# A change to a kernel

A Trainium2 kernel in raw Bass. Each change is traced through the code before it is run; then its result is given, and at the end why.

## The inputs

From the reference program:

~~~python
D_MODEL = 1024
BATCH = 1
SEQ = 512
DEPTH = 2
DEC_BATCH = 8
DEC_SEQ = 8
PAST_LEN = 256
PAGE_SIZE = 128
N_A = DEPTH // 2
N_B = DEPTH - N_A
CONV_W = 31
N_HEADS = 16
N_KV = 4
GROUP = N_HEADS // N_KV
HEAD_DIM = D_MODEL // N_HEADS
KV_W = N_KV * HEAD_DIM
Q_W = N_HEADS * HEAD_DIM
L_CMP = 32
STRIDE = 16
CMP_R = L_CMP // STRIDE
CMP_HID = 2 * HEAD_DIM
L_SEL = 64
TOP_N = 16
WINDOW = 512
Q_BLK = 128
D_FF = (8 * D_MODEL + 3 * 256 - 1) // (3 * 256) * 256
N_MOD = 6 * DEPTH + 4
EPS = 1e-6
FORCE = 1e3
NEG = -1e30
kernel_name = 'yoco_conformer_nsa_decoder_step'
~~~

The reference program's inputs, by name, type and shape:

~~~text
x_prompt: float32 [1, 512, 1024]
x_sample: float32 [8, 8, 1024]
cache_kv: float32 [20, 128, 4, 4, 64]
page_table: int32 [8, 2]
state_win: float32 [8, 256, 2, 4, 64]
state_conv: float32 [1, 8, 30, 1024]
c_prompt: float32 [1, 1024]
c_sample: float32 [8, 1024]
w_ada: float32 [1024, 16384]
b_ada: float32 [16384]
norm_g: float32 [2, 2, 1024]
conv_w_pw1: float32 [1, 1024, 2048]
conv_b_pw1: float32 [1, 2048]
conv_w_dw: float32 [1, 31, 1024]
conv_b_dw: float32 [1, 1024]
conv_ln_g: float32 [1, 1024]
conv_ln_b: float32 [1, 1024]
conv_w_pw2: float32 [1, 1024, 1024]
ffn_w_up: float32 [2, 1024, 5632]
ffn_w_down: float32 [2, 2816, 1024]
kv_norm_g: float32 [1024]
w_kv: float32 [1024, 1536]
w_cmp1: float32 [2, 32, 64, 128]
w_cmp2: float32 [2, 128, 64]
pe_cmp: float32 [2, 32, 64]
nsa_w_in: float32 [1, 1024, 1072]
nsa_w_o: float32 [1, 1024, 1024]
final_norm_g: float32 [1024]
~~~

## The kernel

This version passes the check below. Parts that the changes do not touch are left out, as marked.

~~~python
from contextlib import ExitStack
import concourse.bass as bass
from concourse import mybir
F32 = mybir.dt.float32
F32R = mybir.dt.float32r
I32 = mybir.dt.int32
ACT = mybir.ActivationFunctionType
ALU = mybir.AluOpType
AX = mybir.AxisListType
P = 128
D = 1024
DC = D // P
# ... lines 13 to 15 left out
T = TP + TS
# ... lines 17 to 32 left out
SLOPES = [2.0 ** (-8.0 * (h + 1) / NH) for h in range(NH)]
R_NG, R_B1, R_BDW, R_LNG, R_LNB, R_KVG, R_FING, R_PE, R_END = 0, 32, 48, 56, 64, 72, 80, 88, 120
NORMS = [(R_NG, 0, 1), (R_NG + 8, 3, 4), (R_KVG, 12, 13), (R_NG + 16, 6, 7), (R_NG + 24, 9, 10), (R_FING, 14, 15)]
GATES = [2, 5, 5, 8, 11, 11]
HALF_NORM = [1, 2, 4, 5]
HALF_RES = [0, 2, 3, 5]
UNITS = []
for _j in range(DC):
    UNITS += [("pw1", 0, DC, _j * P, P), ("pw1", 0, DC, D + _j * P, P)]
U_PW2 = len(UNITS)
UNITS += [("pw2", 0, DC, _m * P, P) for _m in range(DC)]
CONV_AT = {2 * j + 4: j for j in range(DC - 2)}
ROWS_AT = {2 * j + 2: j for j in range(DC - 1)}
def _ffn_units(layer):
    out = []
    for hf in range(2):
        for p in range(FHC):
            out += [(f"up{layer}", 0, DC, hf * FH + p * P, P), (f"up{layer}", 0, DC, FF + hf * FH + p * P, P)]
        out += [(f"down{layer}", hf * FH, FHC, m * P, P) for m in range(DC)]
    return out
U_FFN = [len(UNITS), 0]
UNITS += _ffn_units(0)
U_KV = len(UNITS)
UNITS += [("kv", 0, DC, _m * P, P) for _m in range(12)]
U_IN = len(UNITS)
UNITS += [("in", 0, DC, _m * P, P) for _m in range(DC)] + [("in", 0, DC, D, 3 * NH)]
U_WO = len(UNITS)
UNITS += [("wo", 0, DC, _m * P, P) for _m in range(DC)]
U_FFN[1] = len(UNITS)
UNITS += _ffn_units(1)
NU = len(UNITS)
F_UNITS = 2 * FHC + DC
STEPS = (CW + 3) // 4
RING = 3
LOOP_PAIRS = 3
LOOPS = FHC // LOOP_PAIRS
assert 2 * LOOP_PAIRS % RING == 0
STRIP = 512
N_STRIP = 16 * D // STRIP
STRIPS_FIRST = 4
ROW_BUF = [0, 1, 2, 3, 4, 5, 6]
ROW_BANK = [0, 1, 2, 0, 1, 2, 2]
# ... lines 75 to 83 stand in the diff
SMP_FRONT = [2, 6, 7, 9, 10, 11, 12, 13]
SMP_BACK = [3, 8, 8, 10, 12, 12, 14, 15]
def KVI(n):
    return PROMPTS[n]
def _blocks(n):
    i = KVI(n)[1]
    return [(2, 0)] + [(br, kb) for br in range(2) for kb in range(i + 1)]
def _back(n):
    steps = len(_blocks(n))
    out = []
    for x_ in range(0, steps, 2):
        out += [("turn", n, y) for y in range(x_, min(x_ + 2, steps))]
        if x_:
            out += [("prod", n, x_ - 2), ("prod", n, x_ - 1)]
    return out + [("prod", n, steps - 1)]
def _attention_plan():
    plan, items = [], []
    def put(m):
        plan.append(m)
        if m[0] == "s_prod" or m[0] == "prod" and m[2] == len(_blocks(m[1])) - 1:
            items.append(("sample" if m[0] == "s_prod" else "prompt", m[1]))
            plan.append(("out", len(items) - 1, 0))
    for j in range(len(PROMPTS) + 1):
        more = j < len(PROMPTS)
        new = [("score", j, a) for a in range(4)] + [("cmp", j, 0)] if more else []
        old = _back(j - 1) if j else [("s_gates", 0, 0), ("p_gates", 0, 0)] + [("vc", h, 0) for h in range(4)]
        seq = new[:1]
        for k in range(1, len(new)):
            seq += old[:1] + new[k:k + 1]
            old = old[1:]
        smp = []
        for b in range(NB):
            if SMP_BACK[b] == j:
                smp += [("s_turn", b, 0), ("s_turn", b, 1), ("s_prod", b, 0), ("s_oturn", b, 0)]
        for b in range(NB):
            if SMP_FRONT[b] == j:
                smp += [("s_keys", b, 0), ("s_keys", b, 1), ("s_score", b, 0), ("s_weigh", b, 0)]
        rest, n_old, n_smp = [], 0, 0
        while n_old < len(old) or n_smp < len(smp):
            if n_smp < len(smp) and (n_smp * max(len(old), 1) < n_old * len(smp) or n_old == len(old)):
                rest.append(smp[n_smp])
                n_smp += 1
# ... lines 126 to 139 left out
assert TURN[("s_gates", 0, 0)] % 2 == 0 and TURN[("p_gates", 0, 0)] % 2 == 1
# ... lines 141 to 146 left out
assert min(WO_AT) > SPLIT_WO
KV_SLOT = {4: 0, 5: 1, 8: 2, 9: 3, 0: 4, 1: 5, 2: 6, 3: 7, 6: 8, 7: 9, 10: 10, 11: 11}
def build(nc, a, o, c):
    ctx = ExitStack()
    with ctx:
# ... lines 152 to 172 left out
        Hh = at("Hh", [P, DC, T], rH, F32R)
        Hl = at("Hl", [P, DC, T], rH + DC * T * 4, F32R)
# ... lines 175 to 183 left out
        assert DC * (CW - 1 + TP) + DC * NB * (CW - 1 + NT) + DC * T <= 2 * FHC * T
        us4 = at("us4", [P, 4, (CW - 1 + NT) * NB], rF + (DC * (CW - 1 + TP) + DC * NB * (CW - 1 + NT) + DC * T) * 4)
        assert (DC * (CW - 1 + TP) + DC * NB * (CW - 1 + NT) + DC * T + 4 * NB * (CW - 1 + NT)) <= 2 * FHC * T
# ... lines 187 to 198 left out
        assert off + 2496 + 1920 <= rF + 2 * FHC * T * 4
        rR = region(RING * FHC * P * 4)
        raw = at("raw", [P, RING, FHC, P], rR)
        PTs = at("PTs", [P, 7, P], rR)
        Ps = at("Ps", [P, 2, 2, NKS], rR + FHC * P * 4)
        rW = region(2 * RING * FHC * P * 4)
        wh = at("wh", [P, RING, FHC, P], rW, F32R)
        wl = at("wl", [P, RING, FHC, P], rW + RING * FHC * P * 4, F32R)
        tabs = at("tabs", [P, NB, NKS], rW)
        KT = at("KT", [P, 2, 2, 2, P], rW + 26624)
        assert NB * NKS * 4 <= 10240 and 26624 + 4096 <= 2 * RING * FHC * P * 4
        mods = place("mods", [P, 16 * DC, 1 + NB])
        rA = region(RING_ADA * 4 * STRIP * 4)
        ada = at("ada", [P, RING_ADA, 4, STRIP], rA)
# ... lines 213 to 227 left out
        assert o3 + 1312 <= rA + RING_ADA * 4 * STRIP * 4
# ... lines 229 to 280 left out
        assert base[0] <= nc.sbuf_usable_end, (base[0], nc.sbuf_usable_end)
        ps = ctx.enter_context(nc.psum_tensor("ps", [P, 8, 512], F32))
        def tile(u, w=P):
            s = 2 * (u % RING)
# ... lines 285 to 291 left out
        def end_unit(g):
            return [U_PW2, U_FFN[0] + F_UNITS + 2 * FHC, U_WO, U_FFN[1] + F_UNITS + 2 * FHC][g] + DC - 2
        def row_of(s_):
            return ada_rows[s_ >= STRIPS_FIRST + 2][:, s_ % 4, :]
# ... lines 296 to 302 left out
        raw_in = [S(f"raw_in{i}") for i in range(RING)]
# ... lines 304 to 306 left out
        ada_used, ada_row, ada_tr, ada_ev = S("ada_used"), S("ada_row"), S("ada_tr"), S("ada_ev")
# ... lines 308 to 313 left out
        def load_unit(sp, u, shift=0):
            name, r0, K, c0, w = UNITS[u]
            slot = u % RING
            src = W[name][r0:r0 + K * P, :].rearrange("(c p) n -> p c n", p=P)
            sp.dma_start(raw[:, slot, 0:K, 0:w], src[:, :, bass.ds(c0 + shift, w)]).then_inc(raw_in[slot], 16)
        def load_ada(sp, n):
            if n >= RING_ADA:
                sp.wait_ge(ada_used, n - RING_ADA + 1)
            c0, k0 = ORDER[n // 2] * STRIP, n % 2 * 4
            sp.dma_start(ada[:, n % RING_ADA], wada[:, k0:k0 + 4, c0:c0 + STRIP]).then_inc(ada_in[n % RING_ADA], 16)
# ... lines 324 to 337 left out
                   8: [("hidden", 1)]}
        CMP_END = {2: [("bias", 0)], 3: [("turn", 1)], 4: [("turn", 3)], 5: [("keys", 0)], 6: [("turn", 5)],
                   7: [("turn", 7)], 8: [("keys", 1)], 9: [("pairs", 0)], 11: [("prompt", 0)]}
        RT_PLAN = {0: [], 1: [0], 2: [1, 2], 3: [3, 4], 4: [5, 6], 5: [7, 8], 6: [9, 10, 11], 7: [12, 13, 14]}
        def turned(eng, m):
            j = TURN[m]
            eng.wait_ge(S("pt_act") if j % 2 else S("pt_dve"), j // 2 + 1)
        def smp_done(eng):
            for par in range(2):
                mine = [b for b in range(NB) if TURN[("s_oturn", b, 0)] % 2 == par]
                if mine:
                    turned(eng, ("s_oturn", mine[-1], 0))
        block = ctx.enter_context(nc.Block())
        @block.sync
        def _(sp):
            sp.dma_start(ident[:], c["ident"]).then_inc(S("id_in"), 16)
            n_ada = 0
            def strips(n):
                nonlocal n_ada
                while n_ada < min(n, 2 * N_STRIP):
                    load_ada(sp, n_ada)
                    n_ada += 1
            u_next = 0
            def unit():
                nonlocal u_next
                if u_next >= RING:
                    sp.wait_ge(lo_ready, u_next - RING + 1)
                load_unit(sp, u_next)
                u_next += 1
            strips(4)
            unit()
            unit()
            strips(8)
            unit()
            strips(9)
            unit()
            strips(11)
            unit()
            strips(12)
            unit()
            strips(2 * (STRIPS_FIRST + STRIPS_AHEAD) + RING_ADA)
            for u in range(2, U_PW2):
# ... lines 380 to 386 stand in the diff
                while u_next < to:
# ... lines 388 to 397 stand in the diff
                    for b in range(NB):
                        if b < 2:
                            sp.wait_ge(tile_done, U_WO)
                        elif b == 2:
                            sp.wait_ge(S("gs_dve"), 2)
                            sp.wait_ge(S("pt_pe"), TURN[("p_gates", 0, 0)] + 1)
                        else:
                            sp.wait_ge(S("s_pv"), b - 2)
                        for pg in range(NPG):
                            page = sp.value_load(pgt[0:1, b * NPG + pg:b * NPG + pg + 1], min_val=0,
                                                 max_val=a["cache_kv"].shape[0] - 1)
                            n = PG // 2
                            sp.dma_start(Cs[b % 3][pg * n:(pg + 1) * n],
                                         page_rows[bass.ds(page, 1), :, :, 512:1024].rearrange("n q e f -> (n q) e f"))\
                                .then_inc(S(f"s_in{b % 3}"), 16)
                        sp.dma_start(Cw[b % 3][:], win_rows[b]).then_inc(S(f"s_in{b % 3}"), 16)
                    sp.wait_ge(S("s_pv"), NB)
                    plain(U_WO + RING)
                for hf in range(2):
                    u0 = U_FFN[layer] + hf * F_UNITS
                    plain(u0)
                    n = 2 * LOOP_PAIRS
                    with sp.Fori(0, LOOPS) as i:
                        for k in range(n):
                            sp.wait_ge(lo_ready, i * n + (u0 + k - RING + 1))
                            load_unit(sp, u0 + k, shift=i * (LOOP_PAIRS * P))
                    u_next = u0 + LOOPS * n
                    plain(u0 + F_UNITS)
            plain(NU)
        @block.gpsimd
        def _(pool):
            def load_rows(bk):
                if bk < 4:
                    src = a["x_prompt"][0, bk * P:(bk + 1) * P, :]
                elif bk == 4:
                    src = a["x_sample"].rearrange("b t d -> (b t) d")
                else:
                    src = a["state_conv"].rearrange("l b t d -> (l b t) d")[120 * (bk - 5):120 * (bk - 4), :]
                pool.dma_start(rows_in(bk), src).then_inc(S(f"xi_in{ROW_BUF[bk]}"), 16)
            for bk in range(5):
                load_rows(bk)
            wd = a["conv_w_dw"].rearrange("a w (c p) -> (a w c) p", p=P)
# ... lines 440 to 457 left out
            pool.wait_ge(ada_used, 2 * STRIPS_FIRST - 1)
            for bk in range(5, 7):
                load_rows(bk)
            pool.wait_ge(tile_done, U_PW2)
# ... lines 462 to 466 left out
            pool.wait_ge(tile_done, U_PW2 + 1)
            pool.wait_ge(ada_ev, 16 * DC)
# ... lines 469 to 550 left out
        def _(act):
            A = nc.scalar.activation
            def split_hi(u, ub=None):
# ... lines 554 to 556 left out
                if ub is None:
                    act.wait_ge(raw_in[u % RING], 16 * (u // RING + 1))
                    if u >= RING:
                        act.wait_ge(tile_done, u - RING + 1)
                else:
                    i, n = ub
                    act.wait_ge(raw_in[u % RING], i * (16 * n // RING) + 16 * (u // RING + 1))
                    act.wait_ge(tile_done, i * n + (u - RING + 1))
                A(wh[:, u % RING, 0:K, 0:w], raw[:, u % RING, 0:K, 0:w], ACT.Copy).then_inc(hi_ready, 1)
            def strip_out(s_, turned):
                if s_ is not None:
                    act.wait_ge(ada_used, 2 * s_ + 2)
                    if s_ >= 4:
                        act.wait_ge(ada_tr, s_ - 3)
                    A(row_of(s_), strip_bank(s_), ACT.Copy).then_inc(ada_row, 1)
                if turned is not None:
                    act.wait_ge(ada_tr, turned + 1)
                    for k in range(4):
                        q = 4 * ORDER[turned] + k
                        A(mods[:, q, :], ps[:, 7, 32 * k:32 * k + 9], ACT.Identity, bias=badaT[:, q:q + 1]).then_inc(ada_ev, 1)
# ... lines 577 to 595 left out
            def hi_half(g, h, cc):
# ... lines 597 to 599 left out
                dst = Hh if k < 5 else xf
                A(dst[:, cc, h * HT:h * HT + n], t2[:, cc % 2, h * HT:h * HT + n], ACT.Identity,
                  bias=mods[:, NORMS[k][1] * DC + cc, 0:1]).then_inc(S("n_hi"), 1)
            def end_stage(g):
# ... lines 604 to 625 left out
                else:
                    act.wait_ge(S("n_s"), 3 * g + 3)
                    A(Hh[:, :, TP:T], fs[:], ACT.Copy).then_inc(S("n_hi"), 1)
                for cc in range(DC):
                    hi_half(g, 1, cc)
            def norm3_hi():
# ... lines 632 to 634 left out
                A(Hh[:, :, TP:T], fs[:], ACT.Copy).then_inc(S("n3_hi"), 1)
                for cc in range(DC):
# ... lines 637 to 639 left out
                    A(Hh[:, cc, 0:TP], t2[:, cc % 2, 0:TP], ACT.Identity,
# ... lines 641 to 676 left out
            strip_out(0, None)
            square0(4, DC)
            strip_out(1, None)
            split_hi(0)
            act.wait_ge(S("vec_dve"), 3)
            strip_out(None, 0)
            split_hi(1)
            root0()
            strip_out(None, 1)
            strip_out(2, None)
            strip_out(None, 2)
            def norm0_smp(q):
                act.wait_ge(S("n0_s"), 3 * q + 3)
                A(Hh[:, 4 * q:4 * q + 4, TP:T], fs[:, 4 * q:4 * q + 4], ACT.Copy).then_inc(S("n0_hi"), 1)
            def norm0_hi(cc):
                act.wait_ge(S("n0_t"), cc + 1)
                A(Hh[:, cc, 0:TP], t2[:, cc % 2, 0:TP], ACT.Identity, bias=mods[:, cc, 0:1]).then_inc(S("n0_hi"), 1)
# ... lines 694 to 697 left out
            strip_out(3, None)
            norm0_hi(3)
            strip_out(None, 3)
# ... lines 701 to 717 left out
                          ACT.Copy).then_inc(S("us4_in"), 1)
            def sample_out(j):
                act.wait_ge(S("cs_pe"), j + 1)
                A(y[:, j, TP:T].rearrange("p (b t) -> p t b", b=NB), ps[:, conv_bank(j), 2 * P:2 * P + TS].rearrange("p (t b) -> p t b", b=NB),
                  ACT.Identity, bias=vT[:, R_BDW + j:R_BDW + j + 1]).then_inc(S("cs_ev"), 1)
            s_ = STRIPS_FIRST
            for j in range(DC):
                for k in range(2):
                    u = 2 * j + k
                    if STRIP_PLAN[u] > 1:
                        strip_out(s_, s_ - 1)
                        s_ += 1
                    if k == 1:
                        act.wait_ge(tile_done, u + 1)
                        if j >= 2:
                            act.wait_ge(tile_free, 2 * (j - 1))
                        else:
                            act.wait_ge(S("n0_lo"), 10)
                        A(halves(t2[:, j % 2, :]), tile(u), ACT.Sigmoid,
                          bias=vT[:, R_B1 + DC + j:R_B1 + DC + j + 1]).then_inc(S("sig"), 1)
                    if u == 1:
                        split_hi(3)
                        strip_out(s_, None)
                        for h in range(2):
                            block_out(6, h)
                        s_ += 1
                    if u:
                        split_hi(u + SPLIT_AHEAD)
                    if u in CONV_AT:
                        sample_out(CONV_AT[u])
                    if STRIP_PLAN[u]:
                        strip_out(s_, s_ - 1)
                        s_ += 1
                    if u in ROWS_AT:
                        sample_rows(ROWS_AT[u])
            act.wait_ge(S("up4_pad"), 1)
            act.wait_ge(tile_free, U_PW2)
            for g in range(4):
                for sh in range(4):
                    n = min(TP + 4 * STEPS - 4, CW - 1 + TP - sh)
                    A(up4[32 * sh:32 * sh + 32, g, 0:n], u_p[32 * g:32 * g + 32, DC - 1, sh:sh + n], ACT.Copy).then_inc(S("up4_in"), 1)
                if g == 1:
# ... lines 760 to 765 stand in the diff
            sample_out(DC - 1)
            act.wait_ge(S("cr_pe"), 1)
            A(stage[0:CW - 1, 0, :].rearrange("p (b f) -> p b f", b=2), ps[0:CW - 1, 0:2, :], ACT.Copy).then_inc(S("cr_ev"), 1)
            A(stage[0:TS, 1, :].rearrange("p (b f) -> p b f", b=2), ps[0:TS, 2:4, :], ACT.Copy).then_inc(S("cr_ev"), 1)
            def ln_squares(h, c0, c1):
                for cc in range(c0, c1):
                    act.wait_ge(S("ln_yc"), DC * h + cc + 1)
                    A(half(sqb[:, cc], h), half(y[:, cc], h), ACT.Square).then_inc(S("ln_sq"), 1)
            def ln_root(h):
                act.wait_ge(S("ln_ss"), h + 1)
                A(half(r, h), ps[:, 4 + h, 0:HT], ACT.Sqrt, scale=1.0 / D, bias=epst[:]).then_inc(S("ln_rms"), 1)
            def ln_hi(h):
                for cc in range(DC):
                    act.wait_ge(S("ln_t"), DC * h + cc + 1)
                    A(half(y[:, cc], h), half(t2[:, cc % 2], h), ACT.Silu, scale=vT[:, R_LNG + cc:R_LNG + cc + 1],
                      bias=vT[:, R_LNB + cc:R_LNB + cc + 1]).then_inc(S("ln_s"), 1)
                    act.wait_ge(S("ln_s"), DC * h + cc + 1)
                    A(half(Hh[:, cc], h), half(y[:, cc], h), ACT.Copy).then_inc(S("ln_hi"), 1)
            A(scrap[:], epst[:], ACT.Sqrt).then_inc(S("ln_tb"), 1)
            act.wait_ge(S("ln_pe"), DC)
            for h in range(2):
                A(half(mu, h), ps[:, 4 + h, 0:HT], ACT.Copy, scale=1.0 / D).then_inc(S("ln_mu"), 1)
            ln_squares(0, 0, DC)
# ... lines 789 to 809 stand in the diff
                    u0 = U_FFN[layer] + hf * F_UNITS
                    q0 = (2 * layer + hf) * FHC
                    for p in range(FHC):
                        ua, q = u0 + 2 * p, q0 + p
                        t = t2[:, q % 2, :]
                        act.wait_ge(tile_done, ua + 1)
                        split_hi(ua + SPLIT_AHEAD)
                        if q >= 2:
                            act.wait_ge(S("ff_lo"), q - 1)
                        A(halves(t), tile(ua), ACT.Silu).then_inc(S("ff_silu"), 1)
# ... lines 820 to 825 stand in the diff
                            square(1 + 2 * layer, m)
            end_stage(0)
            ffn(0)
            end_stage(1)
            def cmp_turn(b):
                act.wait_ge(S("ct_pe"), b + 1)
                if b == 4:
                    act.wait_ge(S("hs_pe"), 2)
                A(CPv[:, :, b % 4].rearrange("p f h n -> p h n f"),
                  ps[:, 7, :].rearrange("p (h n f) -> p h n f", h=NKV, f=8), ACT.Copy).then_inc(S("cp_act"), 1)
            def cmp_hidden(g2):
                n = 4 * NKV * NCS
                for t in range(2):
                    act.wait_ge(S("hs_pe"), 2 * g2 + t + 1)
                    if t == 0 and g2 == 1:
                        act.wait_ge(S("kc_pe"), 1)
                    dst = t2[:, 1, 0:n] if t == 0 else hv_s[:, g2 * n:(g2 + 1) * n]
                    A(dst, ps[:, 6 + t, 0:n], ACT.Silu, bias=peb[:, t:t + 1]).then_inc(S("hc"), 1)
            def cmp_bias():
                act.wait_ge(S("hp_pe"), 1)
                A(peb[:], ps[:, 6, 0:2], ACT.Copy).then_inc(S("hc"), 1)
                act.wait_ge(S("hc"), 1)
            def cmp_prompt(t):
                act.wait_ge(S("hp_pe"), 2 + t)
                A(hps[:, t, 0:G * NCP], ps[:, 6 + t, 0:G * NCP], ACT.Silu, bias=peb[:, t:t + 1]).then_inc(S("hc"), 1)
            def compress(steps):
                for what, arg in steps:
                    if what == "bias":
                        cmp_bias()
                    elif what == "turn":
                        cmp_turn(arg)
                    elif what == "hidden":
                        cmp_hidden(arg)
            for f in range(12):
                if f == 3:
                    act.wait_ge(S("n_lo"), 34)
                compress(CMP_MID.get(f, []))
                split_hi(U_KV + f + SPLIT_AHEAD)
                compress(CMP_END.get(f, []))
            def rows_out(k):
                tb, g3 = k // 3, k % 3
                n = P if tb < 4 else TS
# ... lines 868 to 971 left out
        def _(dve):
            V = nc.vector
            def split_lo(u):
# ... lines 975 to 978 left out
                V.tensor_tensor(wl[:, u % RING, 0:K, 0:w], raw[:, u % RING, 0:K, 0:w],
                                wh[:, u % RING, 0:K, 0:w].bitcast(F32), ALU.subtract).then_inc(lo_ready, 1)
            def per_seq(ap):
                return ap.unsqueeze(3).to_broadcast([P, DC, NB, NT])
            def coefficients(k, n):
                g0, sh, sc = NORMS[k]
                dve.wait_ge(ada_ev, 2 * max(4 * (sh + 1), 4 * (sc + 1)))
# ... lines 986 to 1020 left out
            def end_stage(g):
# ... lines 1022 to 1032 left out
                def low(h, cc):
                    n = HT if h == 0 else TP - HT
                    if k < 5:
                        dve.wait_ge(S("n_hi"), 17 * g + 9 * h + cc + 1)
                        V.scalar_tensor_tensor(Hl[:, cc, h * HT:h * HT + n], t2[:, cc % 2, h * HT:h * HT + n],
                                               mods[:, sh * DC + cc, 0:1], Hh[:, cc, h * HT:h * HT + n].bitcast(F32),
# ... lines 1039 to 1076 left out
                if k < 5:
                    dve.wait_ge(S("n_hi"), 17 * g + 9)
                    V.tensor_tensor(Hl[:, :, TP:T], fs[:], Hh[:, :, TP:T].bitcast(F32), ALU.subtract).then_inc(S("n_lo"), 1)
# ... lines 1080 to 1083 left out
            def norm3():
# ... lines 1085 to 1101 left out
                V.tensor_tensor(Hl[:, :, TP:T], fs[:], Hh[:, :, TP:T].bitcast(F32), ALU.subtract).then_inc(S("n3_lo"), 1)
                for cc in range(DC):
                    dve.wait_ge(S("n3_hi"), cc + 2)
                    V.scalar_tensor_tensor(Hl[:, cc, 0:TP], t2[:, cc % 2, 0:TP], mods[:, sh * DC + cc, 0:1],
                                           Hh[:, cc, 0:TP].bitcast(F32), ALU.add, ALU.subtract).then_inc(S("n3_lo"), 1)
# ... lines 1107 to 1157 left out
            def norm0(q):
                c4 = slice(4 * q, 4 * q + 4)
                dve.wait_ge(ada_ev, 8 * (q + 1))
# ... lines 1161 to 1178 left out
                def low(cc):
                    dve.wait_ge(S("n0_hi"), cc + q + 2)
                    V.scalar_tensor_tensor(Hl[:, cc, 0:TP], t2[:, cc % 2, 0:TP], mods[:, cc, 0:1],
                                           Hh[:, cc, 0:TP].bitcast(F32), ALU.add, ALU.subtract).then_inc(S("n0_lo"), 1)
# ... lines 1183 to 1185 left out
                V.tensor_tensor(Hl[:, c4, TP:T], fs[:, c4, :], Hh[:, c4, TP:T].bitcast(F32), ALU.subtract).then_inc(S("n0_lo"), 1)
# ... lines 1187 to 1251 left out
            dve.wait_ge(tile_free, U_PW2)
# ... lines 1253 to 1261 left out
                dve.wait_ge(S("ln_mu"), h + 1)
                for cc in range(DC):
                    V.tensor_tensor(half(y[:, cc], h), half(y[:, cc], h), half(mu, h), ALU.subtract).then_inc(S("ln_yc"), 1)
            def ln_t(h, cc):
                if cc >= 2:
                    dve.wait_ge(S("ln_s"), DC * h + cc - 1)
                V.tensor_tensor(half(t2[:, cc % 2], h), half(y[:, cc], h), half(r, h), ALU.mult).then_inc(S("ln_t"), 1)
            for h in range(2):
                dve.wait_ge(S("ln_rms"), h + 1)
                V.reciprocal(half(r, h), half(r, h)).then_inc(S("ln_r"), 1)
                dve.wait_ge(S("ln_r"), h + 1)
                dve.wait_ge(S("ln_yc"), 2 * DC)
                ln_t(h, 0)
                ln_t(h, 1)
                for cc in range(DC):
                    if cc + 2 < DC:
                        ln_t(h, cc + 2)
                    dve.wait_ge(S("ln_hi"), DC * h + cc + 1)
                    V.tensor_tensor(half(Hl[:, cc], h), half(y[:, cc], h), half(Hh[:, cc], h).bitcast(F32), ALU.subtract).then_inc(S("ln_lo"), 1)
            dve.wait_ge(ada_ev, 8 * 3)
            for m in range(DC - 2):
                residual(0, m, U_PW2 + m)
                split_lo(U_PW2 + m + SPLIT_AHEAD)
                add_square(0, m)
            def ffn(layer):
                for hf in range(2):
                    u0 = U_FFN[layer] + hf * F_UNITS
                    q0 = (2 * layer + hf) * FHC
                    for p in range(FHC):
                        q = q0 + p
                        split_lo(u0 + 2 * p + SPLIT_AHEAD)
                        dve.wait_ge(tile_done, u0 + 2 * p + 2)
                        dve.wait_ge(S("ff_silu"), q + 1)
                        t = halves(t2[:, q % 2, :])
                        V.tensor_tensor(t, tile(u0 + 2 * p + 1), t, ALU.mult).then_inc(tile_free, 2)
                        split_lo(u0 + 2 * p + 1 + SPLIT_AHEAD)
                        dve.wait_ge(S("ff_hi"), q + 1)
                        V.tensor_tensor(al[:, p, :], t2[:, q % 2, :], ah[:, p, :].bitcast(F32), ALU.subtract).then_inc(S("ff_lo"), 1)
                    dve.wait_ge(x_upd, DC * (1 + 3 * layer + hf))
                    for m in range(DC - 2 if hf else DC):
                        u = u0 + 2 * FHC + m
                        residual(1 + 3 * layer + hf, m, u)
# ... lines 1304 to 1310 stand in the diff
            dve.wait_ge(S("n_lo"), 34)
            def cmp_turn(b):
                dve.wait_ge(S("ct_pe"), b + 1)
                if b == 4:
                    dve.wait_ge(S("hs_pe"), 1)
                V.tensor_copy(CPk[:, :, b % 4].rearrange("p f h n -> p h n f"),
                              ps[:, 6, :].rearrange("p (h n f) -> p h n f", h=NKV, f=8)).then_inc(S("cp_dve"), 1)
            def cmp_keys(g2):
                dve.wait_ge(S("kc_pe"), g2 + 1)
                src = ps[0:64, 6, 0:4 * NKV * NCS].rearrange("p (b h n) -> p h b n", b=4, h=NKV)
                for par in range(2):
                    V.tensor_copy(kcT_s[64 * par:64 * par + 64, :, 4 * g2:4 * g2 + 4, :], src[:, par::2]).then_inc(S("kc_dve"), 1)
            def cmp_pairs():
                dve.wait_ge(S("cr_out"), 16 * (1 + NT))
                for th in range(2 * NKV):
                    for par in range(2):
                        src = kvT[64 * (th % 2):64 * (th % 2) + 64, KV_SLOT[th // 2], par:TP:2]
                        V.tensor_copy(P2[64 * par:64 * par + 64, :, th].rearrange("p f n -> p n f"),
                                      src.rearrange("p (n f) -> p n f", f=8)).then_inc(S("p2"), 1)
            def cmp_prompt_out():
                dve.wait_ge(S("kc_pe"), 3)
                for par in range(2):
                    V.tensor_copy(kcT_p[64 * par:64 * par + 64, :, :],
                                  ps[0:64, 6, 0:G * NCP].rearrange("p (h n) -> p h n", n=NCP)).then_inc(S("kc_dve"), 1)
                dve.wait_ge(S("kc_pe"), 4)
                V.tensor_copy(vc_p[0:NCP].rearrange("p h d -> p (h d)"), ps[0:NCP, 7, 0:NKV * HD]).then_inc(S("kc_dve"), 1)
            def compress(steps):
                for what, arg in steps:
                    if what == "turn":
                        cmp_turn(arg)
                    elif what == "keys":
                        cmp_keys(arg)
                    elif what == "pairs":
                        cmp_pairs()
            for f in range(12):
                u = U_KV + f
                compress(CMP_MID.get(f, []))
                dve.wait_ge(tile_done, u + 1)
                V.tensor_copy(halves(kvT[:, KV_SLOT[f], :]), tile(u)).then_inc(tile_free, 1)
                split_lo(u + SPLIT_AHEAD)
                if f == 9:
                    dve.wait_ge(tile_free, u + 1)
# ... lines 1353 to 1398 left out
            def weights(n):
# ... lines 1400 to 1411 left out
                if i == 0:
                    V.tensor_tensor(z, z, maskc[:].unsqueeze(1).to_broadcast([P, G, NCP]), ALU.mult).then_inc(S("zmask"), 1)
                    dve.wait_ge(S("zmask"), sum(KVI(k)[1] == 0 for k in range(n + 1)))
# ... lines 1415 to 1526 left out
        def _(pe):
# ... lines 1528 to 1530 left out
            def dense(u, hi, lo, ready=None, tiles=1, midway=None, ahead=None):
                K, w = UNITS[u][2], UNITS[u][4]
                pe.wait_ge(lo_ready, u + tiles)
                if u + tiles > RING:
                    pe.wait_ge(tile_free, u + tiles - RING)
                for k in range(K):
                    if ahead:
                        ahead(k)
                    if ready:
                        ready(k)
                    if midway and k == K // 2:
                        midway()
                    for v in range(u, u + tiles):
                        s = v % RING
                        for i, (wt, rt) in enumerate(((wh, hi), (wh, lo), (wl, hi))):
# ... lines 1546 to 1550 left out
            def strip_half(s_, hf):
                n = 2 * s_ + hf
                pe.wait_ge(ada_in[n % RING_ADA], 16 * (n // RING_ADA + 1))
                if hf == 0 and s_ >= 2:
                    pe.wait_ge(ada_row, s_ - (s_ == 2))
                if hf == 0 and s_ == 1:
                    pe.wait_ge(S("xi_dve"), 5)
                    pe.wait_ge(S("xi_act"), 5)
                for k in range(4):
                    for g in range(4):
                        last = M(strip_bank(s_)[32 * g:32 * g + 32], cpad[:, 4 * hf + k, :], ada[:, n % RING_ADA, k, g * P:g * P + P],
                                 start=(hf == 0 and k == 0), stop=(hf == 1 and k == 3))
                last.then_inc(ada_used, 1)
            def strip(s_):
                strip_half(s_, 0)
                strip_half(s_, 1)
            convs = 0
            def turn_strip(s_):
                pe.wait_ge(ada_row, s_ + 1)
                if convs:
                    pe.wait_ge(S("cs_ev"), convs)
                if s_:
                    pe.wait_ge(ada_ev, 4 * s_)
                tr(ps[:, 7, 0:P], row_of(s_)).then_inc(ada_tr, 1)
# ... lines 1575 to 1583 left out
            def block_of(u, k, h, hi, lo, K):
                s = u % RING
                for i, (wt, rt) in enumerate(((wh, hi), (wh, lo), (wl, hi))):
# ... lines 1587 to 1589 left out
            def last_pair(g, hi, lo):
                u0 = end_unit(g)
                K = UNITS[u0][2]
                for h in range(2):
                    for u in (u0, u0 + 1):
                        if h == 0:
                            pe.wait_ge(lo_ready, u + 1)
                            pe.wait_ge(tile_free, u + 1 - RING)
                        for k in range(K):
                            if h == 1 and u == u0 and k == 4:
                                stat_half(g, 0)
                            last = block_of(u, k, h, hi, lo, K)
                        last.then_inc(S("tile_half") if h == 0 else tile_done, 1)
            def first_three(g):
                u0 = end_unit(g) + 2
                pe.wait_ge(lo_ready, u0 + 2)
                pe.wait_ge(tile_free, u0 + 2 - RING)
                for k in range(DC):
# ... lines 1608 to 1610 left out
                    for u in (u0, u0 + 1):
                        block_of(u, k, 0, Hh, Hl, DC)
                pe.wait_ge(lo_ready, u0 + 3)
                pe.wait_ge(tile_free, u0 + 3 - RING)
                for k in range(DC):
                    block_of(u0 + 2, k, 0, Hh, Hl, DC)
                for k in range(DC):
                    pe.wait_ge(S("n_lo"), 17 * g + 9 + k + 1)
                    for u in (u0, u0 + 1):
                        last = block_of(u, k, 1, Hh, Hl, DC)
                        if k == DC - 1:
                            last.then_inc(tile_done, 1)
                for k in range(DC):
                    last = block_of(u0 + 2, k, 1, Hh, Hl, DC)
# ... lines 1625 to 1663 left out
            turn_strip(0)
            pe.wait_ge(S("st_a0"), 6)
            sum_chunk(sqb[:, 4, :], 4, S("st_c0"), DC - 3, bank=4)
            turn_strip(1)
            strip_half(2, 0)
            strip_half(2, 1)
            turn_strip(2)
# ... lines 1671 to 1676 left out
            def first_strips(k):
                if k == 1:
                    strip_half(3, 1)
                    turn_strip(3)
# ... lines 1681 to 1684 left out
            s_ = STRIPS_FIRST + STRIPS_AHEAD
            def next_strip():
                nonlocal s_
                strip(s_)
                turn_strip(s_ - 1)
                s_ += 1
            def sample_conv(j):
                pe.wait_ge(S("taps_in") if j < 2 else S("taps_dve"), j + 1 if j < 2 else j - 1)
                pe.wait_ge(S("us4_in") if j < DC - 1 else S("us4_dve"), 16 * (j + 1) if j < DC - 1 else 16)
                for i in range(STEPS):
                    for g in range(4):
                        last = M(ps[32 * g:32 * g + 32, conv_bank(j), 2 * P:2 * P + TS], taps4[:, j % 2, g, i, :],
                                 us4[:, g, 4 * i * NB:(4 * i + NT) * NB], start=(i == 0), stop=(i == STEPS - 1))
                last.then_inc(S("cs_pe"), 1)
            dense(0, Hh, Hl, normed0, tiles=2, ahead=first_strips)
            strip_half(4, 1)
            block_in(6)
            pe.wait_ge(S("xi_act"), 9)
            for u in range(2, U_PW2):
                dense(u, Hh, Hl, midway=next_strip if STRIP_PLAN[u] > 1 else None)
                if u in CONV_AT:
                    pe.wait_ge(ada_ev, 4 * (s_ - 1))
                    sample_conv(CONV_AT[u])
                    convs += 1
                if STRIP_PLAN[u]:
                    next_strip()
            pe.wait_ge(ada_ev, 4 * (s_ - 1))
            sample_conv(DC - 2)
            convs += 1
            next_strip()
            pe.wait_ge(tile_free, U_PW2)
            for cc in range(DC):
                tr(ps[0:CW - 1, cc // 4, (cc % 4) * P:(cc % 4 + 1) * P], u_p[:, cc, TP:TP + CW - 1])
            for cc in range(DC):
                last = tr(ps[0:TS, 2 + cc // 4, (cc % 4) * P:(cc % 4 + 1) * P],
                          u_s[:, cc, CW - 1:, :].rearrange("p t b -> p (t b)"))
            last.then_inc(S("cr_pe"), 1)
            def sum_y(cc):
                pe.wait_ge(S("cs_ev"), cc + 1)
                pe.wait_ge(S("conv"), (CW + 1) * (cc + 1))
                sum_chunk(y[:, cc, :], cc, S("ln_pe"), bank=4)
            for cc in range(DC - 2):
                sum_y(cc)
# ... lines 1728 to 1740 stand in the diff
            pe.wait_ge(S("cs_ev"), DC)
            pe.wait_ge(S("pc_ev"), 1)
            sum_chunk(y[:, DC - 1, :], DC - 1, S("ln_pe"), bank=4)
            for h in range(2):
                pe.wait_ge(S("ln_mu"), 2)
                for cc in range(DC):
# ... lines 1747 to 1753 stand in the diff
                pe.wait_ge(lo_ready, u0 + 2)
                for h in range(2):
                    for k in range(DC):
                        pe.wait_ge(S("ln_lo"), DC * h + k + 1)
                        for u in (u0, u0 + 1):
                            last = block_of(u, k, h, Hh, Hl, DC)
                            if h == 1 and k == DC - 1:
                                last.then_inc(tile_done, 1)
# ... lines 1762 to 1771 stand in the diff
                    dense(u0, hi, lo, ready, tiles=tiles)
# ... lines 1773 to 1785 stand in the diff
                    q0 = (2 * layer + hf) * FHC
                    if hf == 0:
# ... lines 1788 to 1793 stand in the diff
            ffn(0)
            w1s = (w1k, w1v)
            def cmp_bias():
                pe.wait_ge(S("w1_in"), 32)
                pe.wait_ge(S("st_rms"), 5)
                for t in range(2):
                    for j in range(LC // 2):
                        last = M(ps[:, 6, t:t + 1], w1s[t][:, j, :], vT[:, R_PE + 16 * t + j:R_PE + 16 * t + j + 1],
                                 start=(j == 0), stop=(j == LC // 2 - 1))
                last.then_inc(S("hp_pe"), 1)
                pe.wait_ge(S("hc"), 1)
            def cmp_turn(b):
                pe.wait_ge(S(f"cc_in{b % 2}"), 64 * (b // 2 + 1))
                if b:
                    pe.wait_ge(S("cp_dve"), b)
                    pe.wait_ge(S("cp_act"), b)
                if b == 4:
                    pe.wait_ge(S("kc_dve"), 2)
                    pe.wait_ge(S("hc"), 3)
                for t in range(2):
                    for h in range(NKV):
                        last = tr(ps[:, 6 + t, h * P:(h + 1) * P], Cb[b % 2][:, NKV * t + h].rearrange("p e d -> p (e d)"))
                last.then_inc(S("ct_pe"), 1)
            def cmp_hidden(g2):
                pe.wait_ge(S("cp_dve"), 4 * g2 + 4)
                pe.wait_ge(S("cp_act"), 4 * g2 + 4)
                n = 4 * NKV * NCS
                for t, cp in enumerate((CPk, CPv)):
                    for j in range(LC // 2):
                        last = M(ps[:, 6 + t, 0:n], w1s[t][:, j, :],
                                 cp[:, j % 8].rearrange("p b h n -> p (b h) n")[:, :, j // 8:j // 8 + NCS],
                                 start=(j == 0), stop=(j == LC // 2 - 1))
                    last.then_inc(S("hs_pe"), 1)
            def cmp_keys(g2):
                n = 4 * NKV * NCS
                pe.wait_ge(S("hc"), 2 + 2 * g2)
                M(ps[0:HD, 6, 0:n], w2t[:, 0, :], t2[:, 1, 0:n], start=True, stop=True).then_inc(S("kc_pe"), 1)
            def cmp_prompt():
                pe.wait_ge(S("p2"), 16)
                pe.wait_ge(S("kc_dve"), 4)
                pe.wait_ge(S("hc"), 5)
                for t in range(2):
# ... lines 1836 to 1861 left out
            for f in range(12):
                if f >= RING:
                    dense(U_KV + f, Hh, Hl, midway=lambda: compress(CMP_MID.get(f, [])))
# ... lines 1865 to 1873 left out
            dense(U_IN, Hh, Hl, normed3, tiles=RING, midway=cmp_prompt_out)
            pe.wait_ge(S("kc_dve"), 7)
            for t in range(DC + 1):
                if t >= RING:
                    dense(U_IN + t, Hh, Hl)
# ... lines 1879 to 2053 left out
            updated(U_WO, Oh, Ol, 2, None, RING)
# ... lines 2055 to 2126 left out
~~~

## The check

Each version is built for the chip and then run in the instruction-level simulator with its race detector on. The run must end, and the outputs must be finite and agree with the reference within bounds. A version can fail by a data race, a semaphore race, a deadlock, NaN or inf, wrong values, a read of memory that it has not written, or a refusal by the build. The simulator fills memory that was never written with NaN and refuses most reads of bytes that still belong to an earlier tile.

## Change 1, to the kernel above

~~~diff
--- before.py
+++ after.py
@@ -75,9 +75,10 @@
 ORDER = [0, 2, 1, 3] + list(range(4, N_STRIP))
 STRIPS_AHEAD = 1
 STRIP_PLAN = [0, 0, 2, 2] + [1, 2] * 5 + [1, 1]
-STRIPS_TAIL, STRIPS_LN, STRIPS_PW2 = 1, 2, 3
+STRIPS_TAIL = 1
+STRIPS_FFN, FFN_PAIR = 5, 2
 assert len(STRIP_PLAN) == U_PW2
-assert STRIPS_FIRST + STRIPS_AHEAD + sum(STRIP_PLAN) + STRIPS_TAIL + STRIPS_LN + STRIPS_PW2 == N_STRIP
+assert STRIPS_FIRST + STRIPS_AHEAD + sum(STRIP_PLAN) + STRIPS_TAIL + STRIPS_FFN == N_STRIP
 RING_ADA = 3
 PROMPTS = [(0, 1), (0, 3), (1, 3), (1, 1), (2, 1), (0, 2), (2, 3), (0, 0),
            (3, 3), (1, 0), (1, 2), (2, 0), (2, 2), (3, 1), (3, 2), (3, 0)]
@@ -380,7 +381,7 @@
                 if u < U_PW2 - 1:
                     unit()
                 strips(n_ada + 2 * STRIP_PLAN[u])
-            strips(2 * (N_STRIP - STRIPS_PW2) + RING_ADA)
+            assert n_ada == 2 * (N_STRIP - STRIPS_FFN) + 1
             assert u_next == U_PW2 + RING
             def plain(to):
                 nonlocal u_next
@@ -388,10 +389,6 @@
                     sp.wait_ge(lo_ready, u_next - RING + 1)
                     load_unit(sp, u_next)
                     u_next += 1
-            for m in range(STRIPS_PW2):
-                plain(U_PW2 + RING + 1 + m)
-                strips(n_ada + 2)
-            assert n_ada == 2 * N_STRIP
             for layer in range(2):
                 if layer:
                     plain(U_WO)
@@ -760,6 +757,9 @@
                     sample_out(DC - 2)
             strip_out(s_, s_ - 1)
             s_ += STRIPS_TAIL
+            strip_out(None, s_ - 1)
+            for n in range(2 * s_ + 1, 2 * s_ + RING_ADA):
+                load_ada(act, n)
             act.wait_ge(S("pc_pe"), 1)
             A(y[:, DC - 1, 0:TP], ps[:, 7, 0:TP], ACT.Identity,
               bias=vT[:, R_BDW + DC - 1:R_BDW + DC]).then_inc(S("pc_ev"), 1)
@@ -789,21 +789,12 @@
             ln_squares(1, 0, 4)
             ln_root(0)
             ln_squares(1, 4, DC)
-            strip_out(s_, s_ - 1)
-            s_ += 1
             ln_root(1)
             ln_hi(0)
-            strip_out(s_, s_ - 1)
-            s_ += 1
             ln_hi(1)
             for m in range(DC - 2):
                 split_hi(U_PW2 + m + SPLIT_AHEAD)
                 square(0, m)
-                if m < STRIPS_PW2:
-                    strip_out(s_, s_ - 1)
-                    s_ += 1
-                elif m == STRIPS_PW2:
-                    strip_out(None, N_STRIP - 1)
             def ffn(layer):
                 act.wait_ge(S("n_lo"), 17 * (1 if layer == 0 else 3))
                 for hf in range(2):
@@ -820,6 +811,11 @@
                         split_hi(ua + 1 + SPLIT_AHEAD)
                         act.wait_ge(tile_free, ua + 2)
                         A(ah[:, p, :], t, ACT.Copy).then_inc(S("ff_hi"), 1)
+                        if layer == 0 and hf == 0 and 0 <= p - FFN_PAIR <= STRIPS_FFN:
+                            n = N_STRIP - STRIPS_FFN + p - FFN_PAIR
+                            strip_out(n if n < N_STRIP else None, n - 1 if p > FFN_PAIR else None)
+                            for k in range(2 * n + RING_ADA, min(2 * n + RING_ADA + 2, 2 * N_STRIP)):
+                                load_ada(act, k)
                     for m in range(DC - 2 if hf else DC):
                         split_hi(u0 + 2 * FHC + m + SPLIT_AHEAD)
                         if hf:
@@ -1304,7 +1300,7 @@
                         split_lo(u + SPLIT_AHEAD)
                         if hf:
                             add_square(1 + 2 * layer, m)
-            dve.wait_ge(ada_ev, 4 * N_STRIP)
+            dve.wait_ge(ada_ev, 4 * (N_STRIP - STRIPS_FFN))
             end_stage(0)
             ffn(0)
             end_stage(1)
@@ -1728,13 +1724,13 @@
             pe.wait_ge(S("taps_dve"), DC - 2)
             pe.wait_ge(S("up4_in"), 16)
             pe.wait_ge(S("cs_ev"), DC - 1)
-            pe.wait_ge(ada_ev, 4 * (s_ - 1))
+            turn_strip(s_ - 1)
+            pe.wait_ge(ada_ev, 4 * s_)
             for i in range(STEPS):
                 for g in range(4):
                     last = M(ps[32 * g:32 * g + 32, 7, 0:TP], taps4[:, (DC - 1) % 2, g, i, :], up4[:, g, 4 * i:4 * i + TP],
                              start=(i == 0), stop=(i == STEPS - 1))
             last.then_inc(S("pc_pe"), 1)
-            pe.wait_ge(ada_row, s_)
             sample_conv(DC - 1)
             convs += 1
             sum_y(DC - 2)
@@ -1747,7 +1743,6 @@
                     pe.wait_ge(S("ln_sq"), DC * h + cc + 1)
                     last = M(ps[:, 4 + h, 0:HT], ones[:], half(sqb[:, cc], h), start=(cc == 0), stop=(cc == DC - 1))
                 last.then_inc(S("ln_ss"), 1)
-            next_strip()
             pe.wait_ge(S("cr_ev"), 2)
             def first_pw2():
                 u0 = U_PW2
@@ -1762,10 +1757,8 @@
                     pe.wait_ge(lo_ready, u0 + 3)
                     for k in range(DC):
                         last = block_of(u0 + 2, k, h, Hh, Hl, DC)
-                    if h == 0:
-                        next_strip()
                 last.then_inc(tile_done, 1)
-            def updated(u0, hi, lo, g, ready, tiles, strips=0, begin=None):
+            def updated(u0, hi, lo, g, ready, tiles, begin=None):
                 if begin:
                     begin()
                 else:
@@ -1773,13 +1766,9 @@
                 for m in range(DC if g is None else DC - 2):
                     if m >= tiles:
                         dense(u0 + m, hi, lo)
-                    if tiles - 1 <= m < tiles - 1 + strips:
-                        next_strip()
-                    elif strips and m == tiles - 1 + strips:
-                        turn_strip(N_STRIP - 1)
                 if g is not None:
                     last_pair(g, hi, lo)
-            updated(U_PW2, Hh, Hl, 0, None, RING, STRIPS_PW2, first_pw2)
+            updated(U_PW2, Hh, Hl, 0, None, RING, first_pw2)
             def ffn(layer):
                 for hf in range(2):
                     u0 = U_FFN[layer] + hf * F_UNITS
@@ -1788,6 +1777,12 @@
                         first_three(2 * layer)
                     for p in range(RING * (hf == 0), 2 * FHC):
                         dense(u0 + p, Hh, Hl)
+                        if layer == 0 and hf == 0 and p % 2 and 0 <= p // 2 - FFN_PAIR <= STRIPS_FFN:
+                            n = N_STRIP - STRIPS_FFN + p // 2 - FFN_PAIR
+                            if n < N_STRIP:
+                                strip(n)
+                            if p // 2 > FFN_PAIR:
+                                turn_strip(n - 1)
                     def ready(cc):
                         pe.wait_ge(S("ff_lo"), q0 + cc + 1)
                     updated(u0 + 2 * FHC, ah, al, 1 + 2 * layer if hf else None, ready, 1)
~~~

### Trace

1. Diff by hunk.
- Constants: `STRIPS_LN`, `STRIPS_PW2` go; `STRIPS_FFN, FFN_PAIR = 5, 2` arrive.
- SP: the loads of `ada` after the pw1 loop go, as do those in the pw2 loop; an assert on `n_ada` arrives.
- ACT tail: `strip_out(None, s_ - 1)` and two `load_ada(act, n)` (`ada`, `ada_in`, `ada_used`).
- ACT LN and pw2: five strip copies and the last evacuation go.
- ACT ffn: `strip_out` plus loads for pairs 2 to 7 of layer 0, half 0.
- DVE: the wait before `end_stage(0)` drops from 128 to 108.
- PE tail: `turn_strip(s_ - 1)` into bank 7 and `ada_ev >= 4 * s_`; the `ada_row` wait goes.
- PE LN and pw2: `next_strip` calls and the final turn go; `updated` loses `strips`.
- PE ffn: `strip(n)` and `turn_strip(n - 1)` after odd `p`.

2. Constants. `N_STRIP` = 16*1024/512 = 32. The plan sums to 4 + 15 + 2 = 21. 4 + 1 + 21 + 1 + 5 = 32, so the assert holds. The removed names have no printed use left.

3. SP count. Before the loop `strips(2 * 5 + 3)` gives 13. The loop over u = 2..15 adds 42, giving 55. The new assert asks 2*27 + 1 = 55. SP therefore loads n = 0..54. The removed `plain(U_PW2 + RING + 1 + m)` calls are absorbed by `plain(u0)`, with the same `lo_ready` wait per unit.

4. PE tail numbers. `s_` starts at 5, reaches 26 after the plan, and 27 after the `next_strip()` that does strip 26 and turn 25. `turn_strip(26)` waits `ada_row >= 27`, `cs_ev >= 7`, `ada_ev >= 104`. ACT's `strip_out(26, 25)` needs `ada_used` 54 and `ada_tr` 26, both already issued by PE, and yields `ada_row` 27 and `ada_ev` 104. `sample_out(DC - 2)` precedes it, so `cs_ev` is 7. No cycle here: PE then raises `ada_tr` to 27, ACT evacuates to 108, and PE's `ada_ev >= 108` passes.

5. Can the convolution overwrite bank 7 under the evacuation? The wait for 108 stands between the turn and the first conv matmul. ACT's `pc_pe` wait comes after its evacuation and after the two loads, whose waits are `ada_used >= 53` and `54`; 54 halves are finished. It does not block.

6. The removed `ada_row` wait before `sample_conv(DC - 1)`: did it protect the strip bank? `turn_strip(26)` has already waited `ada_row >= 27`, the same value. The protection survives.

7. Loads from ACT. n = 55 goes to slot 1, n = 56 to slot 2; n = 54 from SP is in slot 0. Slot 1's last reader was half 52, covered by `ada_used >= 53`; slot 2's was half 53, covered by 54. The increments on `ada_in[1]`, first SP's for 52 and then ACT's for 55, are ordered through PE's wait and `ada_used`, so two DMAs never share one semaphore in flight. The Trainium skill's DMA page allows plain copies from ACT, and its warning about two transfers filling one count does not apply.

8. ACT ffn loop. p = 2: n = 27, `strip_out(27, None)`, loads range(57, 59) with waits 55 and 56. p = 3: n = 28, turned 27, loads 59 and 60. p = 5: n = 30, loads range(63, 64). p = 6: n = 31, empty. p = 7: n = 32, `strip_out(None, 31)`, empty. All 64 halves are loaded exactly once. FHC is 11, so pair 7 exists.

9. PE ffn loop. It begins at p = 3. p = 3 gives pair 1, nothing; p = 5 does strip 27; p = 7 strip 28 and turn 27; p = 13 strip 31 and turn 30; p = 15 turn 31. Strip 27 reads halves 54 and 55 with waits `ada_in[0] >= 304` and `ada_in[1] >= 304`; these are the 19th loads of those slots. `ada_row >= 27` is met. Turn 27 needs `ada_row` 28, from ACT p = 2, and `ada_ev` 108.

10. Does ACT block PE in a cycle? At ACT p = 2, `tile_free >= ua + 2` means dense(u0+5) ended, so PE's next item is strip 27, whose inputs were issued in the tail. ACT proceeds to 28 rows. PE then runs units 6 and 7; their weights need `split_hi`, already issued at p = 1 and at p = 2 before its strip copy. At p = 3 ACT waits `ada_used` 58, half 57 having been loaded at p = 2. At p = 7 ACT waits `ada_tr` 32, given at PE p = 15, after a dense that ACT has already seen finish. DVE takes no part. No cycle is found.

11. PSUM in FFN. `tile(u)` starts at bank 0, 2 or 4. Turns use bank 7. The definition of `strip_bank` is left out; strips ran beside pw2 tiles before, and the wait `ada_row >= s_` guards its reuse. Stage 0 statistics may share bank 6 or 7, but `first_three` waits `n_lo` up to 17 before p = 3, so those norms are complete. Bank 7's pc result was guarded by `pc_ev`, and the last sample conv by `cs_ev >= DC`.

12. Is `mods` read too early now that DVE waits only 108? Stage 0's norm is (3, 4): 8*5 = 40. Gates reach 11, thus 96. The KV norm uses 12 and 13: `coefficients` waits 2*max(52, 56) = 112, itself. The final norm waits 128. If the left-out part of `end_stage(0)` asked for the KV coefficients, it would hang; `HALF_NORM = [1, 2, 4, 5]` points to norm 1 for g = 0 and 2 for g = 1.

13. Memory life. Region `rA` is overlaid by other tensors, and `ada` now lives into the FFN. The pool queue has `pool.wait_ge(ada_ev, 16 * DC)` = 128 = 4*32, which still means all strips are done. It now passes at pair 7; its consumers printed (`w1_in`, `cc_in`) come after `ffn(0)`. Does `ada_rows` lie under `ah`/`al`? Region `rF` is 12672 words, of which the conv layout fills 12592, so 4 KiB of rows live during the conv does not fit there. The placement of `cpad` and `badaT` is left out.

14. New operands: the ACT and PE operations are the existing forms, legal as before. Local `n` and `k` in the ffn shadow nothing used afterwards; `t` is untouched.

15. Weighing. Counts, ring slots and cross-engine order all close. The riskiest new access is the `ada` ring kept alive in FFN over a shared region, closed by `pool.wait_ge(ada_ev, 16 * DC)`. The remaining doubt is unseen lines: a hidden wait on all strips, or a buffer reused at FFN start. The forecast is a pass.

Verdict before the run: it passes the check (chance of passing: 80 in 100).

### Result

The version passed the check. It also gave the right result on a Trainium2 chip.

## Why change 1 passed

A near version failed with a data race:

~~~text
RaceCondition: Single-core race (core 0)
WRITE(ada_80) without proper synchronization with prior op WRITE(ada_80) that updates ada_in0 to 304, but this WRITE only waited on ada_in0 >= 288. Both are SDMA packets (numbered per (queue, engine) ring, over the whole run, in the order their producers registered them): prior is packets on HWDGE queue of SP (qSPDynamicHW) engines 0,1,2,3,4,5,6,7,8,9,10,11,12,13,14,15 (#74 on engine 0); current is packets on HWDGE queue of Activation (qActDynamicHW) engines 0,1,2,3,4,5,6,7,8,9,10,11,12,13,14,15 (#10 on engine 0): different DMA queues, and nothing but a waited semaphore orders packets across q [cut]
[cut]
~~~

From that version to this one:

~~~diff
--- before.py
+++ after.py
@@ -382,5 +382,5 @@
                     unit()
                 strips(n_ada + 2 * STRIP_PLAN[u])
-            strips(2 * (N_STRIP - STRIPS_FFN))
+            assert n_ada == 2 * (N_STRIP - STRIPS_FFN) + 1
             assert u_next == U_PW2 + RING
             def plain(to):
@@ -759,5 +759,5 @@
             s_ += STRIPS_TAIL
             strip_out(None, s_ - 1)
-            for n in range(2 * s_, 2 * s_ + RING_ADA):
+            for n in range(2 * s_ + 1, 2 * s_ + RING_ADA):
                 load_ada(act, n)
             act.wait_ge(S("pc_pe"), 1)
@@ -1725,5 +1725,6 @@
             pe.wait_ge(S("up4_in"), 16)
             pe.wait_ge(S("cs_ev"), DC - 1)
-            pe.wait_ge(ada_ev, 4 * (s_ - 1))
+            turn_strip(s_ - 1)
+            pe.wait_ge(ada_ev, 4 * s_)
             for i in range(STEPS):
                 for g in range(4):
@@ -1731,6 +1732,4 @@
                              start=(i == 0), stop=(i == STEPS - 1))
             last.then_inc(S("pc_pe"), 1)
-            turn_strip(s_ - 1)
-            pe.wait_ge(ada_ev, 4 * s_)
             sample_conv(DC - 1)
             convs += 1
~~~

The place most easily broken is the handover of the `ada` ring from SP to ACT. SP's calls end with `n_ada` at 13 + 42 = 55, so SP has loaded halves 0 to 54. Half 54 uses slot 0 and brings `ada_in[0]` to 16*19 = 304. ACT must therefore start at 55, which `range(2 * s_ + 1, 2 * s_ + RING_ADA)` does with `s_` = 27. The line `assert n_ada == 2 * (N_STRIP - STRIPS_FFN) + 1` fixes the same count on SP's side. Later `range(2 * n + RING_ADA, ...)` covers 57 to 63, so each half has one loader.

The near version began ACT at `2 * s_`, that is 54. Its `strips(2 * (N_STRIP - STRIPS_FFN))` asked SP for 54 and did nothing, since 55 were already issued. Half 54 was loaded twice into slot 0. The message says exactly this: SP's write updates `ada_in0` to 304, while ACT's write had waited only for 288, the 18th load. The rule, from the message and the DMA page of the Trainium skill, is that only a waited semaphore orders DMAs on different queues. `ada_used >= 52` proves half 51 consumed and says nothing of SP's load of 54.

The trace in hindsight. The forecast was right. Steps 3, 7 and 8 decided it: SP stops after 54, ACT loads 55 and 56, and the loop loads 57 to 63. Recounted, these hold. Step 10 is false where it says "DVE takes no part": the `tile_free` that ACT awaits there is raised by DVE's `V.tensor_tensor(...).then_inc(tile_free, 2)`, and PE awaits DVE's `lo_ready`. Its finding of no cycle still stands, since ACT waits for that `tile_free` before each strip copy, and PE's strips and turns there wait on nothing from DVE. Steps 10 to 13 leaned on left-out lines: the value of `SPLIT_AHEAD`, `strip_bank`, the middle of `end_stage`, and the placement over `rA`. The pass settles the doubts about a hidden wait for all strips and about a buffer reused at the start of the FFN.

To carry over. When the tail of a ring's loads moves to another engine's DMA queue, count the last index the old queue really issues, prefetch included, and check that the new queue starts at the next one, since slot-free waits do not order it behind a load already in flight.
